# A change to a kernel

A Trainium2 kernel in Tile. Each change is traced through the code before it is run; then its result is given, and at the end why.

## The inputs

From the reference program:

~~~python
D_MODEL = 1024
BATCH = 1
SEQ = 1024
DEPTH = 1
CHUNK = 64
LEFT_CHUNKS = 8
BAND = (LEFT_CHUNKS + 1) * CHUNK
Q_BLOCK = 128
EPS = 1e-6
NEG = -1e30
A_HEADS = 8
A_HEAD_DIM = 64
A_WIDTH = A_HEADS * A_HEAD_DIM
REL_CLIP = 128
B_HEADS = 4
B_HEAD_DIM = 64
B_V_DIM = 2 * B_HEAD_DIM
B_QK_WIDTH = B_HEADS * 2 * B_HEAD_DIM
B_WIDTH = B_HEADS * B_V_DIM
T5_BUCKETS = 32
T5_MAX_DIST = 128
N_BRANCH = 2
D_FF = 2816
MIX_IN = 3 * A_WIDTH + 2 * B_QK_WIDTH + B_WIDTH + N_BRANCH * D_MODEL
SPLITS = list(np.cumsum([A_WIDTH, A_WIDTH, A_WIDTH, B_QK_WIDTH, B_QK_WIDTH, B_WIDTH]).tolist())
kernel_name = "hybrid_chunk_band_diff_attn_gated_macaron"
_drawn_inputs = setup_inputs
def setup_inputs(seed: int = 0) -> dict:
    key = jax.random.key(seed)
    ks = jax.random.split(key, 24)
    def dense(k, shape, fan_in):
        return jax.random.normal(k, shape, jnp.float32) * (fan_in ** -0.5)
    def gain(k, shape):
        return 1.0 + 0.05 * jax.random.normal(k, shape, jnp.float32)
    L = DEPTH
    return {
        "x": jax.random.normal(ks[0], (BATCH, SEQ, D_MODEL), jnp.float32),
        "ffn1_norm": gain(ks[1], (L, D_MODEL)),
        "ffn1_w_in": dense(ks[2], (L, D_MODEL, 2 * D_FF), D_MODEL),
        "ffn1_w_out": dense(ks[3], (L, D_FF, D_MODEL), D_FF),
        "mix_norm": gain(ks[4], (L, D_MODEL)),
        "w_mix_in": dense(ks[5], (L, D_MODEL, MIX_IN), D_MODEL),
        "b_gate": 0.02 * jax.random.normal(ks[6], (L, N_BRANCH * D_MODEL), jnp.float32),
        "rel_bias_a": 0.1 * jax.random.normal(ks[7], (L, A_HEADS, 2 * REL_CLIP + 1), jnp.float32),
        "lambda_q1": 0.1 * jax.random.normal(ks[8], (L, B_HEAD_DIM), jnp.float32),
        "lambda_k1": 0.1 * jax.random.normal(ks[9], (L, B_HEAD_DIM), jnp.float32),
        "lambda_q2": 0.1 * jax.random.normal(ks[10], (L, B_HEAD_DIM), jnp.float32),
        "lambda_k2": 0.1 * jax.random.normal(ks[11], (L, B_HEAD_DIM), jnp.float32),
        "subln_g": gain(ks[12], (L, B_V_DIM)),
        "t5_bias": 0.1 * jax.random.normal(ks[13], (B_HEADS, T5_BUCKETS), jnp.float32),
        "w_branch_a": dense(ks[14], (L, A_WIDTH, D_MODEL), A_WIDTH),
        "w_branch_b": dense(ks[15], (L, B_WIDTH, D_MODEL), B_WIDTH),
        "w_o": dense(ks[16], (L, D_MODEL, D_MODEL), D_MODEL),
        "ffn2_norm": gain(ks[17], (L, D_MODEL)),
        "ffn2_w_in": dense(ks[18], (L, D_MODEL, 2 * D_FF), D_MODEL),
        "ffn2_w_out": dense(ks[19], (L, D_FF, D_MODEL), D_FF),
        "final_norm": gain(ks[20], (D_MODEL,)),
    }
def setup_inputs(seed=0):
    import zlib
    import numpy as np
    out = dict(_drawn_inputs(seed))
    spreads = {}
    factors = {'b_gate': 8.0,
     'rel_bias_a': 8.0,
     'lambda_k1': 8.0,
     'lambda_q2': 8.0,
     'subln_g': 3.158,
     't5_bias': 2.675,
     'ffn2_norm': 3.146}
    for name, (base, spread) in spreads.items():
        noise = np.random.default_rng([zlib.crc32(name.encode()), seed]).standard_normal(out[name].shape)
        drawn = base * np.exp(spread * noise) if base else spread * noise
        out[name] = __import__('jax').numpy.asarray(drawn.astype(out[name].dtype))
    for name, factor in factors.items():
        out[name] = (out[name] * factor).astype(out[name].dtype)
    return out
~~~

## The kernel

This version passes the check below.

~~~python
import math
from contextlib import ExitStack
import concourse.bass as bass
import concourse.tile as tile
from concourse import mybir
from concourse.masks import make_identity
from concourse._compat import with_exitstack
F32 = mybir.dt.float32
F32R = mybir.dt.float32r
AF = mybir.ActivationFunctionType
ALU = mybir.AluOpType
PSUM = bass.MemoryType.PSUM
DRAM = bass.MemoryType.DRAM
P = 128
S = 1024
D = 1024
NT = S // P
KT = D // P
HALF = 512
FF = 2816
NF = FF // P
A_HEADS, A_DIM = 8, 64
B_HEADS, B_DIM = 4, 64
REL_CLIP = 128
EPS = 1e-6
BIG = 1e30
LAMBDA_INIT = 0.8 - 0.6 * math.exp(0.0)
QA, KA, VA, QB, KB, VB, GATE = 0, 512, 1024, 1536, 2048, 2560, 3072
T5_RUNS = [
    (-1023, -91, 15), (-90, -64, 14), (-63, -46, 13), (-45, -32, 12),
    (-31, -23, 11), (-22, -16, 10), (-15, -12, 9), (-11, -8, 8),
    (-7, -7, 7), (-6, -6, 6), (-5, -5, 5), (-4, -4, 4), (-3, -3, 3),
    (-2, -2, 2), (-1, -1, 1), (0, 0, 0), (1, 1, 17), (2, 2, 18), (3, 3, 19),
    (4, 4, 20), (5, 5, 21), (6, 6, 22), (7, 7, 23), (8, 11, 24),
    (12, 15, 25), (16, 22, 26), (23, 31, 27), (32, 45, 28), (46, 128, 29),
]
RAW, WU, TF, TT = 6, 20, 8, 3
EXJ = 4
RATE = (.5, .5, .5, .5)
WA = 640
EA = 768
WB = 1024
EB = 1152
@with_exitstack
def hybrid_layer_kernel(ctx, tc, x, ffn1_norm, ffn1_w_in, ffn1_w_out, mix_norm, w_mix_in,
                        b_gate, rel_bias_a, lambda_q1, lambda_k1, lambda_q2, lambda_k2,
                        subln_g, t5_bias, w_branch_a, w_branch_b, w_o, ffn2_norm,
                        ffn2_w_in, ffn2_w_out, final_norm, out):
    nc = tc.nc
    x, out = x[0], out[0]
    w_mix = w_mix_in[0]
    const = ctx.enter_context(tc.tile_pool(name="const", bufs=1))
    small = ctx.enter_context(tc.tile_pool(name="small", bufs=4))
    sb = ctx.enter_context(tc.tile_pool(name="sb", bufs=1))
    dram = ctx.enter_context(tc.tile_pool(name="dram", bufs=1, space=DRAM))
    def big(shape, name, dtype=F32R):
        return sb.tile(shape, dtype, tag="big", bufs=14, name=name)
    def raw_tile(shape, name="raw", dtype=F32):
        return sb.tile(shape, dtype, tag="raw", bufs=RAW, name=name)
    def unit(shape, name="unit"):
        return sb.tile(shape, F32R, tag="w", bufs=WU, name=name)
    def temp(shape, name="temp"):
        return sb.tile(shape, F32, tag="f", bufs=TF, name=name)
    def wtemp(shape, name, dtype=F32):
        return sb.tile(shape, dtype, tag="t", bufs=TT, name=name)
    def branch_unit(shape, name):
        return wtemp(shape, name, F32R)
    ident = const.tile([P, P], F32, name="ident")
    make_identity(nc, ident)
    junk = const.tile([P, HALF], mybir.dt.bfloat16, name="junk")
    neg_half = const.tile([P, 1], F32, name="neg_half")
    nc.vector.memset(neg_half, -0.5)
    def split(src, hi, lo, scale=None, on_pool=False):
        if scale is None:
            nc.scalar.copy(out=hi, in_=src)
        else:
            nc.scalar.activation(out=hi, in_=src, func=AF.Copy, scale=scale)
        h = hi.bitcast(F32)
        if scale is None:
            (nc.gpsimd if on_pool else nc.vector).tensor_tensor(out=lo, in0=src, in1=h, op=ALU.subtract)
        else:
            nc.vector.scalar_tensor_tensor(out=lo, in0=src, scalar=scale, in1=h,
                                           op0=ALU.mult, op1=ALU.subtract)
    def split_units(src, make=unit, on_pool=False):
        hi, lo = (make(list(src.shape), n) for n in ("whi", "wlo"))
        split(src, hi, lo, on_pool=on_pool)
        return hi, lo
    def add(out_, a, b, op=ALU.add):
        nc.vector.tensor_tensor(out=out_, in0=a, in1=b, op=op)
    def w_cols(w, c0, n, k0=0, nk=KT):
        return w.rearrange("(k p) f -> p k f", p=P)[:, k0:k0 + nk, c0:c0 + n]
    def load(src, tile_):
        nc.sync.dma_start(out=tile_, in_=src)
        return tile_
    def move(eng, dst, src):
        eng.dma_start(out=dst.bitcast(F32), in_=src.bitcast(F32))
    def mm3(ps, a, b, first, last):
        nc.tensor.matmul(ps, a[0], b[0], start=first, stop=False)
        nc.tensor.matmul(ps, a[0], b[1], start=False, stop=False)
        nc.tensor.matmul(ps, a[1], b[0], start=False, stop=last)
    def load_gain(g):
        t = sb.tile([P, D], F32, tag="gain", bufs=1, name="gain")
        nc.scalar.dma_start(out=t, in_=g.partition_broadcast(P))
        return t
    def rsqrt(v):
        r = small.tile([P, 1], F32, tag="r", name="r")
        nc.gpsimd.tensor_tensor(out=r, in0=v, in1=neg_half, op=ALU.pow)
        return r
    def rstd_row(xt):
        ssq = small.tile([P, 2], F32, tag="ssq", name="ssq")
        for d in range(2):
            nc.scalar.activation(out=junk, in_=xt[:, d * HALF:(d + 1) * HALF], func=AF.Square,
                                 scale=D ** -0.5, accum_out=ssq[:, d:d + 1])
        v = small.tile([P, 1], F32, tag="v", name="v")
        nc.vector.scalar_tensor_tensor(out=v, in0=ssq[:, 0:1], scalar=EPS, in1=ssq[:, 1:2],
                                       op0=ALU.add, op1=ALU.add)
        return rsqrt(v)
    PRODUCTS = (("A11", "B11"), ("A12", "B21"), ("S1", "T1"), ("S2", "T2"),
                ("S3", "T3"), ("S4", "B22"), ("A22", "N4"))
    U_OPS = tuple(a for a, _ in PRODUCTS)
    def new_u():
        return {n: tuple(big([P, 4, HALF], f"{n}{c}") for c in "hl") for n in U_OPS}
    def norm_pair(pr, xt, gain, u, ps):
        diag = []
        for h in range(2):
            r = rstd_row(xt[h])
            dg = small.tile([P, P], F32, tag="dg", bufs=3, name="dg")
            nc.vector.tensor_scalar(out=dg, in0=ident, scalar1=r, scalar2=None, op0=ALU.mult)
            diag.append(dg)
            for d in range(2):
                c = slice(d * HALF, (d + 1) * HALF)
                nc.gpsimd.tensor_tensor(out=xt[h][:, c], in0=xt[h][:, c], in1=gain[:, c], op=ALU.mult)
        c = slice(pr * P, (pr + 1) * P)
        def block(h, d):
            tr = ps.tile([P, 4, P], F32, tag="tr", bufs=2, name="tr")
            for k in range(4):
                nc.tensor.matmul(tr[:, k, :], xt[h][:, d * HALF + k * P:d * HALF + (k + 1) * P], diag[h],
                                 start=True, stop=True)
            return tr
        def put(name, src, on_pool=False):
            hi, lo = u[name]
            split(src, hi[:, :, c], lo[:, :, c], on_pool=on_pool)
        a21 = temp([P, 4, P], "a21")
        nc.scalar.copy(out=a21, in_=block(1, 0))
        a22 = block(1, 1)
        s1 = temp([P, 4, P], "s1")
        add(s1, a22, a21)
        put("A22", a22)
        a11 = block(0, 0)
        put("A11", a11)
        s2, s3, s4 = (temp([P, 4, P], f"s{n}") for n in (2, 3, 4))
        add(s2, s1, a11, ALU.subtract)
        add(s3, a11, a21, ALU.subtract)
        a12 = block(0, 1)
        put("A12", a12)
        add(s4, a12, s2, ALU.subtract)
        for n, s in (("S1", s1), ("S2", s2), ("S4", s4), ("S3", s3)):
            put(n, s, n in ("S4", "S3"))
    def weight_ops(blocks, shape, on_pool=()):
        t = {}
        def diff(name, a, b):
            t[name] = wtemp(shape, name)
            add(t[name], a, b, ALU.subtract)
            return t[name]
        def get(name):
            if name == "T1":
                diff("T1", blocks["B12"], blocks["B11"])
            elif name == "T2":
                diff("T2", blocks["B22"], t["T1"])
            elif name == "T3":
                diff("T3", blocks["B22"], blocks["B12"])
            elif name == "N4":
                diff("N4", blocks["B21"], t["T2"])
            return split_units(t[name] if name in t else blocks[name], on_pool=name in on_pool)
        return get
    class Combine:
        def __init__(self, ps, shape, sink):
            self.ps, self.shape, self.sink, self.held = ps, shape, sink, {}
        def acc(self):
            n = math.prod(self.shape[1:])
            full = self.ps.tile([P, HALF], F32, tag="mm", bufs=6, name="prod")[:, :n]
            return full if len(self.shape) == 2 else full.rearrange("p (a b) -> p a b", a=self.shape[1])
        def after(self, m, p):
            h = self.held
            if m == 0:
                h["u"] = temp(self.shape, "u")
                nc.scalar.copy(out=h["u"], in_=p)
            elif m == 1:
                c11 = temp(self.shape, "c11")
                add(c11, p, h["u"])
                self.sink(0, 0, c11)
            elif m == 2:
                h["p5"] = p
            elif m == 3:
                add(h["u"], p, h["u"])
                h["c12"] = temp(self.shape, "c12")
                add(h["c12"], h["p5"], h["u"])
            elif m == 4:
                add(h["u"], p, h["u"])
                c22 = temp(self.shape, "c22")
                add(c22, h["p5"], h["u"])
                self.sink(1, 1, c22)
            elif m == 5:
                add(h["c12"], p, h["c12"])
                self.sink(0, 1, h["c12"])
            else:
                add(h["u"], p, h["u"])
                self.sink(1, 0, h["u"])
    def strassen_t(w, c1, c2, u, ps, make_sink, pieces=1):
        r1, r2 = (load(w_cols(w, c, P), raw_tile([P, KT, P])) for c in (c1, c2))
        get = weight_ops({"B11": r1[:, :4], "B21": r1[:, 4:], "B12": r2[:, :4], "B22": r2[:, 4:]},
                         [P, 4, P], ("T3", "N4", "B22") if pieces > 1 else ())
        n = HALF // pieces
        ops = {}
        for piece in range(pieces):
            c = slice(piece * n, (piece + 1) * n)
            ch = Combine(ps, [P, n], make_sink(piece * n, n))
            for m, (an, bn) in enumerate(PRODUCTS):
                if piece == 0:
                    ops[bn] = get(bn)
                acc = ch.acc()
                for k in range(4):
                    mm3(acc, [v[:, k, :] for v in ops[bn]], [v[:, k, c] for v in u[an]], k == 0, k == 3)
                ch.after(m, acc)
    def ffn_in(w_in, u, ps, h_d, extra=None):
        silu = []
        for j in range(NF):
            if j == EXJ and extra:
                with tc.issue_after(silu[-1].ins):
                    extra(ps)
            def make_sink(c0, n, j=j):
                keep = {}
                def sink(th, blk, ap):
                    if blk == 0:
                        silu.append(nc.scalar.activation(out=ap, in_=ap, func=AF.Silu))
                    keep[th, blk] = ap
                    if (th, 0) in keep and (th, 1) in keep:
                        h = keep[th, 1]
                        nc.vector.tensor_tensor(out=h, in0=h, in1=keep[th, 0], op=ALU.mult)
                        nc.sync.dma_start(out=h_d[j][:, th * HALF + c0:th * HALF + c0 + n], in_=h)
                return sink
            strassen_t(w_in, j * P, FF + j * P, u, ps, make_sink, 2 if j == 0 else 1)
    def ffn_out(w_out, h_d, x_src, x_part, ps, finish):
        xu = [big([P, 2, D], "x", F32) for _ in range(NT // 2)]
        xs = [xu[t // 2][:, t % 2, :] for t in range(NT)]
        for t in range(NT):
            nc.scalar.dma_start(out=xs[t], in_=x_src[t])
        groups = [range(j, j + 2) for j in range(0, NF, 2)]
        for g, js in enumerate(groups):
            last = g == len(groups) - 1
            hs, ws = [], []
            for j in js:
                hr = load(h_d[j], raw_tile([P, S]))
                wr = load(w_out[j * P:(j + 1) * P, :], raw_tile([P, D]))
                hs.append([split_units(hr[:, c * HALF:(c + 1) * HALF]) for c in range(2)])
                ws.append([split_units(wr[:, c * HALF:(c + 1) * HALF]) for c in range(2)])
            for t in ([4, 0, 5, 1, 6, 2, 7, 3] if last else range(NT)):
                xt = xs[t]
                if last and x_part:
                    xt = load(x_part[t], raw_tile([P, D], "xt"))
                tc_ = slice((t % 4) * P, (t % 4 + 1) * P)
                for dh in range(2):
                    c = slice(dh * HALF, (dh + 1) * HALF)
                    po = ps.tile([P, HALF], F32, tag="mm", bufs=6, name="po")
                    for n in range(len(js)):
                        mm3(po, [v[:, tc_] for v in hs[n][t // 4]], ws[n][dh], n == 0, n == len(js) - 1)
                    nc.vector.scalar_tensor_tensor(out=xt[:, c], in0=po, scalar=0.5, in1=xt[:, c],
                                                   op0=ALU.mult, op1=ALU.add)
                if last:
                    finish(t, xt)
                elif x_part and g == len(groups) - 2:
                    nc.sync.dma_start(out=x_part[t], in_=xt)
    def drams(n, shape, name, dtype=F32):
        return [dram.tile(shape, dtype, name=f"{name}{i}") for i in range(n)]
    h_d = drams(NF, [P, S], "h")
    x_part = drams(NT, [P, D], "xp")
    x_mid = drams(NT, [P, D], "xm")
    x_mix = drams(NT, [P, D], "xx")
    q_d = drams(8, [2, P, S], "q", F32R)
    k_d = drams(8, [2, P, S], "k", F32R)
    v_d = drams(2, [S, 2 * HALF], "v", F32R)
    g_d = drams(2 * KT, [P, S], "g")
    ta_d = drams(KT, [P, S], "ta")
    diag_a = dram.tile([A_HEADS, P, EA], F32, name="diag_a")
    diag_b = dram.tile([B_HEADS, P, EB], F32, name="diag_b")
    rows = lambda a: [a[t * P:(t + 1) * P, :] for t in range(NT)]
    gsub = const.tile([P, 1], F32, name="gsub")
    bg = const.tile([P, 16], F32, name="bg")
    neg_lam = const.tile([P, 1], F32, name="neg_lam")
    lams = []
    def skewed(diag, h, length, p0, p1, c0, c1):
        return bass.AP(diag.tensor, diag.offset + h * P * length + P - 1 + p0 * (length - 1) + c0,
                       [[length - 1, p1 - p0], [1, c1 - c0]])
    def setup(ps):
        def stage(shape, name):
            return sb.tile(shape, F32, tag="gain", bufs=1, name=name)
        ea = stage([A_HEADS, EA], "ea")
        n_clip = EA - (2 * REL_CLIP + 1)
        nc.scalar.dma_start(out=ea[:, n_clip:], in_=rel_bias_a[0])
        nc.vector.tensor_scalar(out=ea[:, n_clip:], in0=ea[:, n_clip:], scalar1=-1.0, scalar2=None, op0=ALU.mult)
        nc.vector.tensor_copy(out=ea[:, :n_clip], in_=ea[:, n_clip:n_clip + 1].to_broadcast([A_HEADS, n_clip]))
        nc.scalar.dma_start(out=diag_a, in_=ea.unsqueeze(1).to_broadcast([A_HEADS, P, EA]))
        tb = small.tile([B_HEADS, 32], F32, tag="tb", bufs=1, name="tb")
        nc.scalar.dma_start(out=tb, in_=t5_bias)
        for e0, e1 in ((0, EB - HALF), (EB - HALF, EB)):
            eb = stage([B_HEADS, EB - HALF], "eb")
            for lo, hi, b in T5_RUNS:
                i0, i1 = max(lo + 1023, e0), min(hi + 1024, e1)
                if i0 < i1:
                    nc.vector.tensor_scalar(out=eb[:, i0 - e0:i1 - e0],
                                            in0=tb[:, b:b + 1].to_broadcast([B_HEADS, i1 - i0]),
                                            scalar1=-1.0, scalar2=None, op0=ALU.mult)
            nc.scalar.dma_start(out=diag_b[:, :, e0:e1],
                                in_=eb[:, :e1 - e0].unsqueeze(1).to_broadcast([B_HEADS, P, e1 - e0]))
        far = small.tile([64, 64], F32, tag="far", bufs=1, name="far")
        nc.vector.memset(far, BIG)
        for diag, heads, length, w in ((diag_a, A_HEADS, EA, WA), (diag_b, B_HEADS, EB, WB)):
            for h in range(heads):
                nc.gpsimd.dma_start(out=skewed(diag, h, length, 0, 64, w - 64, w), in_=far)
                if diag is diag_a:
                    nc.gpsimd.dma_start(out=skewed(diag, h, length, 64, P, 0, 64), in_=far)
        for q, k in ((lambda_q1, lambda_k1), (lambda_q2, lambda_k2)):
            qk = []
            for v in (q, k):
                vt = small.tile([P, B_DIM], F32, tag="lv", bufs=2, name="lv")
                nc.scalar.dma_start(out=vt, in_=v[0].partition_broadcast(P))
                qk.append(vt)
            dot = small.tile([P, 1], F32, tag="dot", name="dot")
            nc.vector.tensor_tensor_reduce(out=qk[0], in0=qk[0], in1=qk[1], scale=1.0, scalar=0.0,
                                           op0=ALU.mult, op1=ALU.add, accum_out=dot)
            lams.append(dot)
        nc.scalar.dma_start(out=gsub, in_=subln_g[0].rearrange("(p o) -> p o", o=1))
        nc.vector.tensor_scalar(out=gsub, in0=gsub, scalar1=1.0 - LAMBDA_INIT, scalar2=None, op0=ALU.mult)
        bg_rows = stage([16, P], "bg_rows")
        nc.scalar.dma_start(out=bg_rows, in_=b_gate[0].rearrange("(j p) -> j p", p=P))
        trb = ps.tile([P, 4, P], F32, tag="tr", bufs=2, name="trb")
        nc.tensor.transpose(trb[:, 0, :16], bg_rows, ident[:16, :16])
        nc.vector.tensor_copy(out=bg, in_=trb[:, 0, :16])
    with tc.tile_pool(name="ps1", bufs=1, space=PSUM) as ps:
        u = new_u()
        for pr in range(4):
            xt = [raw_tile([P, D], "xt") for _ in range(2)]
            for h in range(2):
                load(rows(x)[pr + 4 * h], xt[h])
            if pr == 0:
                gain = load_gain(ffn1_norm[0])
            norm_pair(pr, xt, gain, u, ps)
        ffn_in(ffn1_w_in[0], u, ps, h_d, setup)
        gain = load_gain(mix_norm[0])
        u2 = {}
        pair = {}
        def finish1(t, xt):
            if not u2:
                u2.update(new_u())
            nc.sync.dma_start(out=x_mid[t], in_=xt)
            pair[t // 4] = xt
            if t < 4:
                norm_pair(t, [pair[0], pair[1]], gain, u2, ps)
        ffn_out(ffn1_w_out[0], h_d, rows(x), x_part, ps, finish1)
        def project_v(br, c0):
            rw = [load(w_cols(w_mix, c0, HALF, 2 * r, 2), raw_tile([P, 2, HALF])) for r in range(4)]
            gets = [weight_ops({"B11": rw[q][:, :, :256], "B12": rw[q][:, :, 256:],
                                "B21": rw[2 + q][:, :, :256], "B22": rw[2 + q][:, :, 256:]},
                               [P, 2, 256]) for q in range(2)]
            def make_sink(a):
                def sink(th, blk, ap):
                    for s in range(2):
                        o = sb.tile([P, HALF], F32R, tag="f", bufs=TF, name="vo")
                        if br == 0:
                            hi = bass.AP(o.tensor, o.offset, [o.ap[0], [256, 2], [192, 2], [1, 64]])
                            lo = bass.AP(o.tensor, o[:, 64:65].offset, [o.ap[0], [256, 2], [64, 2], [1, 64]])
                            src = ap[:, s, :].rearrange("p (a b d) -> p a b d", a=2, b=2)
                        else:
                            hi, lo = (o.rearrange("p (h c d) -> p h c d", h=2, c=2)[:, :, c, :] for c in range(2))
                            src = ap[:, s, :].rearrange("p (h d) -> p h d", h=2)
                        split(src, hi, lo)
                        t = 4 * th + 2 * a + s
                        move(nc.sync, v_d[br][t * P:(t + 1) * P, blk * HALF:(blk + 1) * HALF], o)
                return sink
            ch = [Combine(ps, [P, 2, 256], make_sink(a)) for a in range(2)]
            for ms in ((0, 1, 2), (3, 4), (5, 6)):
                ops = {}
                for a in range(2):
                    for m in ms:
                        an, bn = PRODUCTS[m]
                        if a == 0:
                            ops[m] = [g(bn) for g in gets]
                        acc = ch[a].acc()
                        for s in range(2):
                            c = slice((2 * a + s) * P, (2 * a + s + 1) * P)
                            for k in range(4):
                                mm3(acc[:, s, :], [v[:, k, c] for v in u2[an]],
                                    [v[:, k % 2, :] for v in ops[m][k // 2]], k == 0, k == 3)
                        ch[a].after(m, acc)
        def qk_sink(n):
            def make_sink(c0, w):
                def sink(th, blk, ap):
                    hi = sb.tile([P, w], F32R, tag="f", bufs=TF, name="qkh")
                    lo = ap.bitcast(F32R)
                    split(ap, hi, ap, scale=-0.125 if blk == 0 else None)
                    for c, v in enumerate((hi, lo)):
                        move(nc.sync, (k_d if blk else q_d)[n][c, :, th * HALF + c0:th * HALF + c0 + w], v)
                return sink
            return make_sink
        def gate_sink(j):
            def make_sink(c0, w):
                def sink(th, blk, ap):
                    nc.scalar.activation(out=ap, in_=ap, func=AF.Sigmoid, bias=bg[:, KT * blk + j:KT * blk + j + 1])
                    nc.sync.dma_start(out=g_d[KT * blk + j][:, th * HALF + c0:th * HALF + c0 + w], in_=ap)
                return sink
            return make_sink
        for n in range(8):
            q0, k0 = (QA, KA) if n < 4 else (QB, KB)
            strassen_t(w_mix, q0 + (n % 4) * P, k0 + (n % 4) * P, u2, ps, qk_sink(n), 1 if n else 2)
            if n < 2:
                project_v(n, (VA, VB)[n])
        for j in range(KT):
            strassen_t(w_mix, GATE + j * P, GATE + D + j * P, u2, ps, gate_sink(j))
    ys = []
    with tc.tile_pool(name="ps2", bufs=1, space=PSUM) as ps:
        e1, e2 = (small.tile([P, 1], F32, tag="le", bufs=2, name="le") for _ in range(2))
        nc.scalar.activation(out=e1, in_=lams[0], func=AF.Exp)
        nc.scalar.activation(out=e2, in_=lams[1], func=AF.Exp)
        nc.vector.tensor_tensor(out=e2, in0=e2, in1=e1, op=ALU.subtract)
        nc.vector.tensor_scalar(out=neg_lam, in0=e2, scalar1=-LAMBDA_INIT, scalar2=None, op0=ALU.add)
        def load_qkv(n):
            qs, ks = big([P, 2, S], "qs"), big([P, 2, S], "ks")
            for h in range(2):
                for c in range(2):
                    half = slice(64 * (h ^ c), 64 * (h ^ c) + 64)
                    move(nc.sync, qs[half, h, :], q_d[n][c, 64 * h:64 * h + 64, :])
            for c in range(2):
                move(nc.sync, ks[64 * c:64 * c + 64], k_d[n][0].rearrange("(h p) s -> p h s", p=64))
            kl = big([P, 2, S], "kl")
            move(nc.sync, kl[:, 0, :], k_d[n][1])
            vt = big([P, NT, 256], "vt")
            move(nc.sync, vt, v_d[n // 4].rearrange("(t p) c -> p t c", p=P)[:, :, (n % 4) * 256:(n % 4 + 1) * 256])
            return qs, ks, kl, vt
        def scores(qkv, h, i, k0, w):
            qs, ks, kl, _ = qkv
            n = 1 if w <= HALF else 2
            wc = w // n
            sc = ps.tile([P, 2, HALF], F32, tag="sc", bufs=2, name="sc")
            r, c = slice(64 * h, 64 * h + 64), slice(i * P, (i + 1) * P)
            for m in range(n):
                kc = slice(k0 + m * wc, k0 + (m + 1) * wc)
                nc.tensor.matmul(sc[:, m, :wc], qs[:, h, c], ks[:, h, kc], start=True, stop=False)
                nc.tensor.matmul(sc[:, m, :wc], qs[r, h, c], kl[r, 0, kc], start=False, stop=True)
            return sc[:, :n, :wc], n
        def softmax(sc, n, nb, dst, rs):
            mn = small.tile([P, 1], F32, tag="mn", name="mn")
            d3 = dst.rearrange("p (n w) -> p n w", n=n)
            nc.vector.tensor_tensor_reduce(out=d3, in0=sc, in1=nb.rearrange("p (n w) -> p n w", n=n),
                                           scale=1.0, scalar=3e38, op0=ALU.add, op1=ALU.min, accum_out=mn)
            nc.scalar.activation(out=dst, in_=dst, func=AF.Exp, bias=mn, scale=-1.0, accum_out=rs)
        def transpose_p(blocks):
            pt = ps.tile([P, 4, P], F32, tag="pt", bufs=2, name="pt")
            for b, p in enumerate(blocks):
                nc.tensor.transpose(pt[:, b, :], p, ident)
            return split_units(pt[:, :len(blocks), :].rearrange("p b q -> p (b q)"))
        def bias_rows(dst, diag, h, length, w):
            nc.sync.dma_start(out=dst, in_=skewed(diag, h, length, 0, P, 0, w))
        def run(jobs, filler=None):
            live = []
            for step, job in enumerate(list(jobs) + [None] * 4):
                for g in [job] + live[::-1] if job else live[::-1]:
                    next(g, None)
                live = (live + [job] if job else live)[-4:]
        def jobs_a(pr):
            ctx_ = {}
            def job(sb_, h):
                if not ctx_:
                    ctx_["qkv"] = load_qkv(pr)
                    ctx_["y"] = big([P, 2, S], "y")
                    ys.append(ctx_["y"])
                    ctx_["nb"] = big([P, 2, S], "nb", F32)
                    for hh in range(2):
                        bias_rows(ctx_["nb"][:, hh, :WA], diag_a, 2 * pr + hh, EA, WA)
                qkv, y, nb = (ctx_[n] for n in ("qkv", "y", "nb"))
                vt = qkv[3]
                i0, i1 = 2 * sb_, 2 * sb_ + 1
                first = [max(0, i - 4) for i in (i0, i1)]
                slots = [(kb, s) for kb in range(first[1], i0 + 1) for s in range(2)]
                if first[0] < first[1]:
                    slots.append((first[0], 0))
                slots.append((i1, 1))
                pms = []
                for s, i in enumerate((i0, i1)):
                    w = (i - first[s] + 1) * P
                    sc, n = scores(qkv, h, i, first[s] * P, w)
                    pm = raw_tile([P, D], "pm")[:, :w]
                    rs = small.tile([P, 1], F32, tag="rs", name="rs")
                    softmax(sc, n, nb[:, h, WA - w:WA], pm, rs)
                    ri = small.tile([P, 1], F32, tag="ri", name="ri")
                    nc.vector.reciprocal(out=ri, in_=rs)
                    nc.gpsimd.tensor_tensor(out=pm, in0=pm, in1=ri.to_broadcast([P, w]), op=ALU.mult)
                    pms.append(pm)
                yield
                yield
                pts = []
                for u0 in range(0, len(slots), 4):
                    pts.append(transpose_p([pms[s][:, (kb - first[s]) * P:(kb - first[s] + 1) * P]
                                            for kb, s in slots[u0:u0 + 4]]))
                yield
                pv = ps.tile([P, 256], F32, tag="pv", bufs=2, name="pv")
                b = 0
                while b < len(slots):
                    kb, s = slots[b]
                    nq = 2 if b + 1 < len(slots) and slots[b + 1][0] == kb else 1
                    o = (b % 4) * P
                    for c in range(2):
                        nc.tensor.matmul(pv[:, s * P:(s + nq) * P], vt[:, kb, 128 * h:128 * h + 128],
                                         pts[b // 4][c][:, o:o + nq * P], start=(b == 0 and c == 0),
                                         stop=(b + nq == len(slots) and c == 1))
                    b += nq
                if h == 0:
                    ctx_["ysum"] = temp([P, 256], "ysum")
                ysum = ctx_["ysum"]
                rh, rl = slice(64 * h, 64 * h + 64), slice(64 - 64 * h, 128 - 64 * h)
                nc.scalar.copy(out=ysum[rh, :], in_=pv[rl, :])
                nc.vector.tensor_tensor(out=ysum[rh, :], in0=pv[rh, :], in1=ysum[rh, :], op=ALU.add)
                if h == 1:
                    c = slice(sb_ * 256, (sb_ + 1) * 256)
                    split(ysum, y[:, 0, c], y[:, 1, c], on_pool=True)
            return [job(sb_, h) for sb_ in range(4) for h in range(2)]
        def branch_a():
            for jj in range(KT // 2):
                wr = load(w_cols(w_branch_a[0], jj * 256, 256, 0, 4), sb.tile([P, 4, 256], F32, tag="gain", bufs=1, name="wa"))
                for j in (2 * jj, 2 * jj + 1):
                    w = split_units(wr[:, :, (j % 2) * P:(j % 2 + 1) * P], branch_unit)
                    for n in range(2):
                        c = slice(n * HALF, (n + 1) * HALF)
                        gl = load(g_d[j][:, c], temp([P, HALF], "gl"))
                        pb = ps.tile([P, HALF], F32, tag="pv", bufs=2, name="pb")
                        for k in range(4):
                            mm3(pb, [v[:, k, :] for v in w], [ys[k][:, v, c] for v in range(2)], k == 0, k == 3)
                        nc.vector.tensor_tensor(out=gl, in0=pb, in1=gl, op=ALU.mult)
                        nc.sync.dma_start(out=ta_d[j][:, c], in_=gl)
                        yield
        def jobs_b(hb, filler):
            ctx_ = {}
            def job(i):
                if not ctx_:
                    ctx_["qkv"] = load_qkv(4 + hb)
                    ctx_["y"] = big([P, 2, S], "y")
                    ys.append(ctx_["y"])
                    ctx_["nb"] = ctx_["qkv"][2][:, 1, :].bitcast(F32)
                    bias_rows(ctx_["nb"], diag_b, hb, EB, WB)
                qkv, y, nb = (ctx_[n] for n in ("qkv", "y", "nb"))
                vt = qkv[3]
                w = (i + 1) * P
                pr, rs = [], []
                for r in range(2):
                    sc, n = scores(qkv, r, i, 0, w)
                    pm = raw_tile([P, WB], "pm")[:, :w]
                    s_ = small.tile([P, 1], F32, tag="rs", name="rs")
                    softmax(sc, n, nb[:, WB - w:], pm, s_)
                    pr.append(pm)
                    rs.append(s_)
                r1, r2 = (small.tile([P, 1], F32, tag="ri", name="ri") for _ in range(2))
                nc.vector.reciprocal(out=r1, in_=rs[0])
                nc.vector.reciprocal(out=r2, in_=rs[1])
                nc.vector.scalar_tensor_tensor(out=r2, in0=r2, scalar=neg_lam, in1=rs[0],
                                               op0=ALU.mult, op1=ALU.mult)
                nc.scalar.activation(out=pr[1], in_=pr[1], func=AF.Copy, scale=r2)
                nc.gpsimd.tensor_tensor(out=pr[0], in0=pr[0], in1=pr[1], op=ALU.add)
                yield
                yield
                pts = []
                for b0 in range(0, i + 1, 4):
                    pts.append(transpose_p([pr[0][:, b * P:(b + 1) * P] for b in range(b0, min(b0 + 4, i + 1))]))
                due[0] += RATE[hb]
                while due[0] >= 1:
                    due[0] -= 1
                    next(filler, None)
                yield
                pv = ps.tile([P, 256], F32, tag="pv", bufs=2, name="pv")
                for kb in range(i + 1):
                    c = slice((kb % 4) * P, (kb % 4 + 1) * P)
                    pt = pts[kb // 4]
                    nc.tensor.matmul(pv, pt[0][:, c], vt[:, kb, :], start=kb == 0, stop=False)
                    nc.tensor.matmul(pv[:, 0:P], pt[1][:, c], vt[:, kb, 0:P], start=False, stop=kb == i)
                o1 = temp([P, P], "o1")
                nc.scalar.activation(out=o1, in_=pv[:, P:], func=AF.Copy, scale=r1)
                nc.vector.scalar_tensor_tensor(out=o1, in0=pv[:, 0:P], scalar=r1, in1=o1,
                                               op0=ALU.mult, op1=ALU.add)
                sq = temp([P, P], "sq")
                v = small.tile([P, 1], F32, tag="v", name="v")
                nc.vector.tensor_tensor_reduce(out=sq, in0=o1, in1=o1, scale=1.0 / P, scalar=EPS,
                                               op0=ALU.mult, op1=ALU.add, accum_out=v)
                dg = small.tile([P, P], F32, tag="dg", bufs=3, name="dg")
                nc.gpsimd.tensor_tensor(out=dg, in0=ident, in1=rsqrt(v).to_broadcast([P, P]), op=ALU.mult)
                yield
                tr = ps.tile([P, 4, P], F32, tag="pt", bufs=2, name="try")
                nc.tensor.matmul(tr[:, 0, :], o1, dg, start=True, stop=True)
                c = slice(i * P, (i + 1) * P)
                split(tr[:, 0, :], y[:, 0, c], y[:, 1, c], scale=gsub)
            return [job(i) for i in range(NT)]
        jobs = []
        for pr in range(4):
            jobs += jobs_a(pr)
        filler = branch_a()
        due = [0]
        for hb in range(4):
            jobs += jobs_b(hb, filler)
        run(jobs)
        for _ in filler:
            pass
    with tc.tile_pool(name="ps3", bufs=1, space=PSUM) as ps:
        def cols(v, g):
            return v.rearrange("p (h c) -> p h c", h=2)[:, :, g * 256:(g + 1) * 256]
        m0 = [big([P, 4, HALF], f"m0{c}") for c in "hlhl"]
        m1 = [big([P, 4, HALF], f"m0{c}") for c in "hlhl"]
        ms = [[], []]
        for jj in range(KT // 2):
            wr = load(w_cols(w_branch_b[0], jj * 256, 256, 0, 4), raw_tile([P, 4, 256]))
            for j in (2 * jj, 2 * jj + 1):
                w = split_units(wr[:, :, (j % 2) * P:(j % 2 + 1) * P], branch_unit)
                for g in range(2):
                    gl = load(cols(g_d[KT + j], g), temp([P, 2, 256], "gl"))
                    ta = load(cols(ta_d[j], g), temp([P, 2, 256], "tA"))
                    pb = ps.tile([P, HALF], F32, tag="mm", bufs=6, name="pb").rearrange("p (h c) -> p h c", h=2)
                    for k in range(4):
                        mm3(pb, [v[:, k, :] for v in w], [cols(ys[4 + k][:, v, :], g) for v in range(2)],
                            k == 0, k == 3)
                    nc.vector.tensor_tensor(out=gl, in0=pb, in1=gl, op=ALU.mult)
                    nc.vector.tensor_tensor(out=gl, in0=gl, in1=ta, op=ALU.add)
                    m = ([m0[2 * (j // 4) + c][:, j % 4, :] for c in range(2)] if g == 0 else
                         [m1[2 * (j // 4) + c][:, j % 4, :] for c in range(2)])
                    split(gl.rearrange("p h c -> p (h c)"), *m)
                    ms[g].append(m)
        gain = load_gain(ffn2_norm[0])
        u3 = None
        for g in range(2):
            toks = [2 * g + 4, 2 * g, 2 * g + 5, 2 * g + 1]
            xt = {t: load(x_mid[t], raw_tile([P, D], "xt")) for t in toks}
            for dh in range(2):
                c = slice(dh * HALF, (dh + 1) * HALF)
                for group in ([toks] if (g, dh) != (1, 1) else [toks[:2], toks[2:]]):
                    po = {t: ps.tile([P, HALF], F32, tag="mm", bufs=6, name="po") for t in group}
                    for k in range(KT):
                        w = split_units(load(w_o[0][k * P:(k + 1) * P, c], wtemp([P, HALF], "wr")))
                        for t in group:
                            n = 2 * (t // 4) + t % 2
                            mm3(po[t], [v[:, n * P:(n + 1) * P] for v in ms[g][k]], w, k == 0, k == KT - 1)
                    for t in group:
                        nc.vector.tensor_tensor(out=xt[t][:, c], in0=po[t], in1=xt[t][:, c], op=ALU.add)
                        if dh == 1:
                            nc.sync.dma_start(out=x_mix[t], in_=xt[t])
                            if t < 4:
                                if u3 is None:
                                    u3 = new_u()
                                norm_pair(t, [xt[t], xt[t + 4]], gain, u3, ps)
        ffn_in(ffn2_w_in[0], u3, ps, h_d)
        gain_f = load_gain(final_norm)
        def finish2(t, xt):
            o = raw_tile([P, D], "o")
            r = rstd_row(xt)
            for d in range(2):
                c = slice(d * HALF, (d + 1) * HALF)
                nc.vector.scalar_tensor_tensor(out=o[:, c], in0=xt[:, c], scalar=r, in1=gain_f[:, c],
                                               op0=ALU.mult, op1=ALU.mult)
                nc.sync.dma_start(out=out[t * P:(t + 1) * P, c], in_=o[:, c])
        ffn_out(ffn2_w_out[0], h_d, x_mix, None, ps, finish2)
_INS = ['x', 'ffn1_norm', 'ffn1_w_in', 'ffn1_w_out', 'mix_norm', 'w_mix_in', 'b_gate', 'rel_bias_a',
        'lambda_q1', 'lambda_k1', 'lambda_q2', 'lambda_k2', 'subln_g', 't5_bias', 'w_branch_a',
        'w_branch_b', 'w_o', 'ffn2_norm', 'ffn2_w_in', 'ffn2_w_out', 'final_norm']
_OUTS = [((1, S, D), 'float32')]
def kernel(**inputs):
    import numpy as _np
    import concourse.bacc as _bacc
    import concourse.tile as _tile
    from concourse import mybir as _mybir
    from concourse.bass_utils import run_bass_kernel_spmd as _run
    nc = _bacc.Bacc("TRN2", target_bir_lowering=False, num_devices=1)
    arrays, args = {}, []
    for name in _INS:
        a = _np.ascontiguousarray(inputs[name])
        arrays[f"in_{name}_dram"] = a
        args.append(nc.dram_tensor(f"in_{name}_dram", a.shape, _mybir.dt.from_np(a.dtype), kind="ExternalInput").ap())
    for i, (shape, dtype) in enumerate(_OUTS):
        dt = _mybir.dt.from_np(_np.dtype(dtype))
        args.append(nc.dram_tensor(f"out_{i}_dram", shape, dt, kind="ExternalOutput").ap())
    with _tile.TileContext(nc, schedule_with_timeline_sim=True) as tc:
        hybrid_layer_kernel(tc, *args)
    r = _run(nc, [arrays], core_ids=[0])
    got = tuple(r.results[0][f"out_{i}_dram"] for i in range(len(_OUTS)))
    return got[0]
~~~

## The check

Each version is built for the chip and then run in the instruction-level simulator with its race detector on. The run must end, and the outputs must be finite and agree with the reference within bounds. A version can fail by a data race, a semaphore race, a deadlock, NaN or inf, wrong values, a read of memory that it has not written, or a refusal by the build. The simulator fills memory that was never written with NaN and refuses most reads of bytes that still belong to an earlier tile. Tile gives a tile its slot at its first write; tiles of one tag take their slots in the order in which the code first writes them, while other ready work may be reordered; a deadlock over slots is found when the kernel is built.

## Change 1, to the kernel above

~~~diff
--- before.py
+++ after.py
@@ -35,7 +35,8 @@
     (12, 15, 25), (16, 22, 26), (23, 31, 27), (32, 45, 28), (46, 128, 29),
 ]
 RAW, WU, TF, TT = 6, 20, 8, 3
-EXJ = 4
+SPARE = ("T3", "N4", "B22")
+POS1, POS2, POS3 = 1,3,1
 RATE = (.5, .5, .5, .5)
 WA = 640
 EA = 768
@@ -120,7 +121,7 @@
     U_OPS = tuple(a for a, _ in PRODUCTS)
     def new_u():
         return {n: tuple(big([P, 4, HALF], f"{n}{c}") for c in "hl") for n in U_OPS}
-    def norm_pair(pr, xt, gain, u, ps):
+    def norm_pair(pr, xt, gain, u, ps, on_vector=False):
         diag = []
         for h in range(2):
             r = rstd_row(xt[h])
@@ -129,7 +130,8 @@
             diag.append(dg)
             for d in range(2):
                 c = slice(d * HALF, (d + 1) * HALF)
-                nc.gpsimd.tensor_tensor(out=xt[h][:, c], in0=xt[h][:, c], in1=gain[:, c], op=ALU.mult)
+                (nc.vector if on_vector else nc.gpsimd).tensor_tensor(
+                    out=xt[h][:, c], in0=xt[h][:, c], in1=gain[:, c], op=ALU.mult)
         c = slice(pr * P, (pr + 1) * P)
         def block(h, d):
             tr = ps.tile([P, 4, P], F32, tag="tr", bufs=2, name="tr")
@@ -206,10 +208,11 @@
             else:
                 add(h["u"], p, h["u"])
                 self.sink(1, 0, h["u"])
-    def strassen_t(w, c1, c2, u, ps, make_sink, pieces=1):
+    def weights(w, c1, c2, on_pool=()):
         r1, r2 = (load(w_cols(w, c, P), raw_tile([P, KT, P])) for c in (c1, c2))
-        get = weight_ops({"B11": r1[:, :4], "B21": r1[:, 4:], "B12": r2[:, :4], "B22": r2[:, 4:]},
-                         [P, 4, P], ("T3", "N4", "B22") if pieces > 1 else ())
+        return weight_ops({"B11": r1[:, :4], "B21": r1[:, 4:], "B12": r2[:, :4], "B22": r2[:, 4:]},
+                          [P, 4, P], on_pool)
+    def strassen_t(get, u, ps, make_sink, pieces=1):
         n = HALF // pieces
         ops = {}
         for piece in range(pieces):
@@ -222,10 +225,15 @@
                 for k in range(4):
                     mm3(acc, [v[:, k, :] for v in ops[bn]], [v[:, k, c] for v in u[an]], k == 0, k == 3)
                 ch.after(m, acc)
+            if piece < pieces - 1:
+                yield
+    def run_all(gen):
+        for _ in gen:
+            pass
     def ffn_in(w_in, u, ps, h_d, extra=None):
         silu = []
         for j in range(NF):
-            if j == EXJ and extra:
+            if j == 4 and extra:
                 with tc.issue_after(silu[-1].ins):
                     extra(ps)
             def make_sink(c0, n, j=j):
@@ -239,7 +247,7 @@
                         nc.vector.tensor_tensor(out=h, in0=h, in1=keep[th, 0], op=ALU.mult)
                         nc.sync.dma_start(out=h_d[j][:, th * HALF + c0:th * HALF + c0 + n], in_=h)
                 return sink
-            strassen_t(w_in, j * P, FF + j * P, u, ps, make_sink, 2 if j == 0 else 1)
+            yield from strassen_t(weights(w_in, j * P, FF + j * P, () if j else SPARE), u, ps, make_sink, 1 if j else 2)
     def ffn_out(w_out, h_d, x_src, x_part, ps, finish):
         xu = [big([P, 2, D], "x", F32) for _ in range(NT // 2)]
         xs = [xu[t // 2][:, t % 2, :] for t in range(NT)]
@@ -338,25 +346,18 @@
         nc.vector.tensor_copy(out=bg, in_=trb[:, 0, :16])
     with tc.tile_pool(name="ps1", bufs=1, space=PSUM) as ps:
         u = new_u()
+        ffn1 = ffn_in(ffn1_w_in[0], u, ps, h_d, setup)
         for pr in range(4):
             xt = [raw_tile([P, D], "xt") for _ in range(2)]
             for h in range(2):
                 load(rows(x)[pr + 4 * h], xt[h])
             if pr == 0:
                 gain = load_gain(ffn1_norm[0])
-            norm_pair(pr, xt, gain, u, ps)
-        ffn_in(ffn1_w_in[0], u, ps, h_d, setup)
-        gain = load_gain(mix_norm[0])
+            norm_pair(pr, xt, gain, u, ps, pr == 0)
+            if pr == POS1:
+                next(ffn1)
+        run_all(ffn1)
         u2 = {}
-        pair = {}
-        def finish1(t, xt):
-            if not u2:
-                u2.update(new_u())
-            nc.sync.dma_start(out=x_mid[t], in_=xt)
-            pair[t // 4] = xt
-            if t < 4:
-                norm_pair(t, [pair[0], pair[1]], gain, u2, ps)
-        ffn_out(ffn1_w_out[0], h_d, rows(x), x_part, ps, finish1)
         def project_v(br, c0):
             rw = [load(w_cols(w_mix, c0, HALF, 2 * r, 2), raw_tile([P, 2, HALF])) for r in range(4)]
             gets = [weight_ops({"B11": rw[q][:, :, :256], "B12": rw[q][:, :, 256:],
@@ -409,13 +410,29 @@
                     nc.sync.dma_start(out=g_d[KT * blk + j][:, th * HALF + c0:th * HALF + c0 + w], in_=ap)
                 return sink
             return make_sink
-        for n in range(8):
-            q0, k0 = (QA, KA) if n < 4 else (QB, KB)
-            strassen_t(w_mix, q0 + (n % 4) * P, k0 + (n % 4) * P, u2, ps, qk_sink(n), 1 if n else 2)
-            if n < 2:
-                project_v(n, (VA, VB)[n])
-        for j in range(KT):
-            strassen_t(w_mix, GATE + j * P, GATE + D + j * P, u2, ps, gate_sink(j))
+        def mixer_in():
+            for n in range(8):
+                q0, k0 = (QA, KA) if n < 4 else (QB, KB)
+                yield from strassen_t(weights(w_mix, q0 + (n % 4) * P, k0 + (n % 4) * P, () if n else SPARE),
+                           u2, ps, qk_sink(n), 1 if n else 2)
+                if n < 2:
+                    project_v(n, (VA, VB)[n])
+            for j in range(KT):
+                yield from strassen_t(weights(w_mix, GATE + j * P, GATE + D + j * P), u2, ps, gate_sink(j))
+        gain = load_gain(mix_norm[0])
+        pair = {}
+        def finish1(t, xt):
+            if not u2:
+                u2.update(new_u())
+            nc.sync.dma_start(out=x_mid[t], in_=xt)
+            pair[t // 4] = xt
+            if t < 4:
+                norm_pair(t, [pair[0], pair[1]], gain, u2, ps)
+                if t == POS2:
+                    next(mix)
+        mix = mixer_in()
+        ffn_out(ffn1_w_out[0], h_d, rows(x), x_part, ps, finish1)
+        run_all(mix)
     ys = []
     with tc.tile_pool(name="ps2", bufs=1, space=PSUM) as ps:
         e1, e2 = (small.tile([P, 1], F32, tag="le", bufs=2, name="le") for _ in range(2))
@@ -562,8 +579,8 @@
                 nc.vector.reciprocal(out=r2, in_=rs[1])
                 nc.vector.scalar_tensor_tensor(out=r2, in0=r2, scalar=neg_lam, in1=rs[0],
                                                op0=ALU.mult, op1=ALU.mult)
-                nc.scalar.activation(out=pr[1], in_=pr[1], func=AF.Copy, scale=r2)
-                nc.gpsimd.tensor_tensor(out=pr[0], in0=pr[0], in1=pr[1], op=ALU.add)
+                nc.vector.scalar_tensor_tensor(out=pr[0], in0=pr[1], scalar=r2, in1=pr[0],
+                                               op0=ALU.mult, op1=ALU.add)
                 yield
                 yield
                 pts = []
@@ -582,8 +599,9 @@
                     nc.tensor.matmul(pv[:, 0:P], pt[1][:, c], vt[:, kb, 0:P], start=False, stop=kb == i)
                 o1 = temp([P, P], "o1")
                 nc.scalar.activation(out=o1, in_=pv[:, P:], func=AF.Copy, scale=r1)
-                nc.vector.scalar_tensor_tensor(out=o1, in0=pv[:, 0:P], scalar=r1, in1=o1,
-                                               op0=ALU.mult, op1=ALU.add)
+                o2 = temp([P, P], "o2")
+                nc.scalar.activation(out=o2, in_=pv[:, :P], func=AF.Copy, scale=r1)
+                nc.gpsimd.tensor_tensor(out=o1, in0=o1, in1=o2, op=ALU.add)
                 sq = temp([P, P], "sq")
                 v = small.tile([P, 1], F32, tag="v", name="v")
                 nc.vector.tensor_tensor_reduce(out=sq, in0=o1, in1=o1, scale=1.0 / P, scalar=EPS,
@@ -610,7 +628,6 @@
         def cols(v, g):
             return v.rearrange("p (h c) -> p h c", h=2)[:, :, g * 256:(g + 1) * 256]
         m0 = [big([P, 4, HALF], f"m0{c}") for c in "hlhl"]
-        m1 = [big([P, 4, HALF], f"m0{c}") for c in "hlhl"]
         ms = [[], []]
         for jj in range(KT // 2):
             wr = load(w_cols(w_branch_b[0], jj * 256, 256, 0, 4), raw_tile([P, 4, 256]))
@@ -624,13 +641,17 @@
                         mm3(pb, [v[:, k, :] for v in w], [cols(ys[4 + k][:, v, :], g) for v in range(2)],
                             k == 0, k == 3)
                     nc.vector.tensor_tensor(out=gl, in0=pb, in1=gl, op=ALU.mult)
-                    nc.vector.tensor_tensor(out=gl, in0=gl, in1=ta, op=ALU.add)
-                    m = ([m0[2 * (j // 4) + c][:, j % 4, :] for c in range(2)] if g == 0 else
-                         [m1[2 * (j // 4) + c][:, j % 4, :] for c in range(2)])
-                    split(gl.rearrange("p h c -> p (h c)"), *m)
+                    if g == 0:
+                        nc.vector.tensor_tensor(out=gl, in0=gl, in1=ta, op=ALU.add)
+                        m = [m0[2 * (j // 4) + c][:, j % 4, :] for c in range(2)]
+                        split(gl.rearrange("p h c -> p (h c)"), *m)
+                    else:
+                        m = sb.tile([P, HALF], F32, tag="w", bufs=WU, name="m1")
+                        nc.vector.tensor_tensor(out=m.rearrange("p (h c) -> p h c", h=2), in0=gl, in1=ta, op=ALU.add)
                     ms[g].append(m)
         gain = load_gain(ffn2_norm[0])
-        u3 = None
+        u3 = {}
+        ffn2 = ffn_in(ffn2_w_in[0], u3, ps, h_d)
         for g in range(2):
             toks = [2 * g + 4, 2 * g, 2 * g + 5, 2 * g + 1]
             xt = {t: load(x_mid[t], raw_tile([P, D], "xt")) for t in toks}
@@ -640,18 +661,21 @@
                     po = {t: ps.tile([P, HALF], F32, tag="mm", bufs=6, name="po") for t in group}
                     for k in range(KT):
                         w = split_units(load(w_o[0][k * P:(k + 1) * P, c], wtemp([P, HALF], "wr")))
+                        m = ms[g][k] if g == 0 else split_units(ms[g][k])
                         for t in group:
                             n = 2 * (t // 4) + t % 2
-                            mm3(po[t], [v[:, n * P:(n + 1) * P] for v in ms[g][k]], w, k == 0, k == KT - 1)
+                            mm3(po[t], [v[:, n * P:(n + 1) * P] for v in m], w, k == 0, k == KT - 1)
                     for t in group:
                         nc.vector.tensor_tensor(out=xt[t][:, c], in0=po[t], in1=xt[t][:, c], op=ALU.add)
                         if dh == 1:
                             nc.sync.dma_start(out=x_mix[t], in_=xt[t])
                             if t < 4:
-                                if u3 is None:
-                                    u3 = new_u()
+                                if not u3:
+                                    u3.update(new_u())
                                 norm_pair(t, [xt[t], xt[t + 4]], gain, u3, ps)
-        ffn_in(ffn2_w_in[0], u3, ps, h_d)
+                                if t == POS3:
+                                    next(ffn2)
+        run_all(ffn2)
         gain_f = load_gain(final_norm)
         def finish2(t, xt):
             o = raw_tile([P, D], "o")
~~~

### Trace

**Step 1. The diff, hunk by hunk.**
- Constants: `EXJ` goes (now a literal 4); `SPARE` and `POS1, POS2, POS3 = 1,3,1` arrive. The tag sizes `RAW, WU, TF, TT = 6, 20, 8, 3` stay.
- `norm_pair` gains `on_vector`, choosing VectorE for the gain product.
- `weights` is split from `strassen_t`, which becomes a generator that yields between pieces; `run_all` drains one.
- `ffn_in` becomes a generator.
- ps1: `ffn1` is advanced at `pr == 1`, the mixer at `t == 3` inside `finish1`.
- ps2: in `jobs_b` the combination of `pr` becomes one VectorE instruction; `o1` is formed from two ScalarE copies and a GpSimd add, with a new `o2` in tag "f".
- ps3: `m1` leaves tag "big"; each is a float32 tile of tag "w", split again at every use; `ffn2` is advanced at `t == 1`.

**Step 2. Are any generators left undriven, or names unbound?**
`strassen_t` is called in `ffn_in` and twice in `mixer_in`, each with `yield from`. `ffn1` ends in `run_all(ffn1)`, `mix` in `run_all(mix)`, `ffn2` in `run_all(ffn2)`. `mix = mixer_in()` precedes the `ffn_out` call whose `finish1` does `next(mix)`. `u3 = {}` is passed to `ffn_in` and filled in place by `u3.update(new_u())`, before `next(ffn2)`. All bodies run and all names are bound.

**Step 3. Does `ffn1` read columns of `u` that are not yet written?**
With pieces = 2, n = 256, so piece 0 reads columns 0 to 255. `norm_pair(pr)` writes `slice(pr * P, (pr + 1) * P)`: pr 0 gives 0 to 127, pr 1 gives 128 to 255. The advance follows pr 1. Piece 1 runs after pr 3. The data is there.

Slots: 14 units of "w" stay held through the yield; the later `norm_pair` calls allocate no "w" tile, and 14 ≤ 20. Raw tiles: four `xt` and two weight tiles make 6; the `xt` of pr 2 wait for pr 0's, whose readers come earlier. That closes.

**Step 4. Is the mixer's early start safe?**
The last group's order is `[4, 0, 5, 1, 6, 2, 7, 3]`, so t = 3 is the final token tile, and all four column blocks of `u2` precede `next(mix)`. The last group of `ffn_out` holds 2·2·2 = 8 units in `hs` and 8 in `ws`, 16 in all. Their final matmuls are issued for t = 7 and t = 3, before the mixer's first unit, and none of them needs a mixer unit. So they release, and the mixer's 14 fit in 20. Closed by the order list.

**Step 5. Are the new ps2 instructions legal?**
`nc.vector.scalar_tensor_tensor(out=pr[0], in0=pr[1], scalar=r2, in1=pr[0]...)` has SBUF operands starting at partition 0, and its output coincides with in1 element for element. The value is pr0 + r2·pr1, as before. For `o1`, ScalarE reads both halves of `pv`, and the GpSimd add reads only `o1` and `o2` in SBUF; the Trainium skill's PSUM page forbids GpSimd any PSUM access, and there is none.

Tag "f" now takes `o1`, `o2`, `sq` and at most one `gl` per step. An `o1` is last read one step later, by the `tr` matmul, so under two steps' worth, at most eight, is live. No stall there.

**Step 6. Does tag "big" still fit in ps3?**
`m0` holds 4. `u3` takes 14 at the first `norm_pair` of g = 0, which follows all of g = 0's matmuls on `m0`; `ys` is finished by then. Without the old `m1`, demand here falls.

**Step 7. Who holds tag "w" in ps3?**
The loop over j = 0 to 7 with g = 1 allocates `m = sb.tile([P, HALF], F32, tag="w", bufs=WU, name="m1")`, and `ms[1]` ends with 8 tiles. `branch_unit` uses tag "t", so nothing else holds "w" there. Each of the 8 is read by `split_units(ms[g][k])` with g = 1, at dh = 0 and again in both groups at dh = 1. None is released before the last of those reads. So 12 slots of 20 remain.

In g = 0, each k takes two units for `w` and releases them after the four tokens' matmuls. That turns over within 12, provided slots come from whatever is free. The unchanged code shows they do: each retained `y` in tag "big" outlives many later tiles of that tag, with 6 "big" tiles per head pair in 14 slots.

**Step 8. What happens at `next(ffn2)`?**
At g = 0, dh = 1, t = 1, column blocks 0 and 1 of `u3` exist, so the data for piece 0 is sound. For each of seven products, `ops[bn] = get(bn)` calls `split_units`, two units of "w" each:

| m | weights | units held | with the 8 `m1` |
|---|---|---|---|
| 0 | B11 | 2 | 10 |
| 3 | T2 | 8 | 16 |
| 5 | B22 | 12 | 20 |
| 6 | N4 | 14 | 22 |

Can a unit be released after its piece 0 matmuls? No: piece 1 calls `mm3(acc, [v[:, k, :] for v in ops[bn]], ...)` with the same `ops`, so all remain held until piece 1. After B22 the 20 slots are full, and N4's `whi` has no slot.

**Step 9. Can reordered work free a slot?**
Two holders exist.

The `m1` tiles are freed by g = 1's splits. Those splits write new "w" units, which come after N4's in code order, and tiles of one tag are first written in that order. So the splits wait for N4's units.

The 12 weight units are freed by piece 1, whose matmuls read `v[:, k, 256:512]` of `u3`. Those columns come from `norm_pair` for t = 2 and 3, in g = 1, after `po` has been summed from the `m` and `w` units of g = 1. These are again "w" tiles behind N4.

Both routes return to N4's `whi`. Could the six spare units of step 3's arithmetic help? No: 20 − 14 = 6 is smaller than the 8 held. The cycle does not depend on timing.

**Step 10. Weighing.**
Steps 2 to 6 leave no wrong values, illegal operand or early read. Steps 7 to 9 give a cycle over the slots of tag "w" that every schedule meets: 8 + 14 = 22 tiles for 20 slots, with each release behind the blocked allocation. Slot deadlocks are found when the kernel is built, so this precedes any simulated fault. The forecast is a deadlock.

Verdict before the run: it deadlocks (chance of passing: 3 in 100).

### Result

The version deadlocked.

~~~text
DeadlockException: Deadlock detected!
Tile gain_18823 (needed by I-18824, InstDMACopy from kernel.py::104) is waiting for a slot of tag 'gain' (without tag= or offset=, a tile's tag is its name) of pool 'sb' (bufs=1); all of that tag's slots are held by gain_14380.
Tile wr_15049 (needed by I-15050, InstDMACopy from kernel.py::94) is waiting for a slot of tag 't' of pool 'sb' (bufs=3); all of that tag's slots are held by N4_14970, wr_15005, wr_15027.
Tile whi_14972 (needed by I-14974, InstTensorCopy from kernel.py::76) is waiting for a slot of tag 'w' of pool 'sb' (bufs=20); all of that tag's slots are held by m1_14057, m1_14102, m1_14149, m1_14194, m1_14241, m1_14286, m1_14333, m1_14378, whi_14848, whi_14867, whi_14889, whi_14908, whi_14930, whi_14950, wlo_14849, wlo_14868, wlo_14890, wlo_14909, wlo_14931, wlo_14951.
Tile x_18825 (needed by I-18829, InstDMACopy from kernel.py::255) is waiting for a slot of tag 'big' of pool 'sb' (bufs=14); all of that tag's slots are held by A11h_14694, A11l_14695, A12h_14696, A12l_14697, A22h_14706, A22l_14707, S1h_14698, S1l_14699, S2h_14700, S2l_14701, S3h_14702, S3l_14703, S4h_14704, S4l_14705.
Tile raw_15843 (needed by I-15844, InstDMACopy from kernel.py::94) is waiting for a slot of tag 'raw' (without tag= or offset=, a tile's tag is its name) of pool 'sb' (bufs=6); all of that tag's slots are held by raw_15694, raw_15696, xt_14993, xt_14995, xt_14997, xt_14999.
If the tiles on a line above must be live at the same time, raise bufs= for their tag or give some of them another tag.
  line 708, in kernel: with _tile.TileContext(nc, schedule_with_timeline_sim=True) as tc:
~~~

## Trying a fix

Steps 8 and 9 found it: 8 `m1` tiles plus 12 weight units hold all 20 slots of "w", and `whi_14972`, N4's unit, has none. The `m1` tiles can leave "w": 14 units plus four per `k` then need 18. DRAM is chosen because "f" has only eight slots.

~~~diff
--- before.py
+++ after.py
@@ -642,11 +642,11 @@
                             k == 0, k == 3)
                     nc.vector.tensor_tensor(out=gl, in0=pb, in1=gl, op=ALU.mult)
+                    nc.vector.tensor_tensor(out=gl, in0=gl, in1=ta, op=ALU.add)
                     if g == 0:
-                        nc.vector.tensor_tensor(out=gl, in0=gl, in1=ta, op=ALU.add)
                         m = [m0[2 * (j // 4) + c][:, j % 4, :] for c in range(2)]
                         split(gl.rearrange("p h c -> p (h c)"), *m)
                     else:
-                        m = sb.tile([P, HALF], F32, tag="w", bufs=WU, name="m1")
-                        nc.vector.tensor_tensor(out=m.rearrange("p (h c) -> p h c", h=2), in0=gl, in1=ta, op=ALU.add)
+                        m = dram.tile([P, HALF], F32, name=f"m1{j}")
+                        nc.sync.dma_start(out=m, in_=gl.rearrange("p h c -> p (h c)"))
                     ms[g].append(m)
         gain = load_gain(ffn2_norm[0])
@@ -662,5 +662,5 @@
                     for k in range(KT):
                         w = split_units(load(w_o[0][k * P:(k + 1) * P, c], wtemp([P, HALF], "wr")))
-                        m = ms[g][k] if g == 0 else split_units(ms[g][k])
+                        m = ms[g][k] if g == 0 else split_units(load(ms[g][k], temp([P, HALF], "m1")))
                         for t in group:
                             n = 2 * (t // 4) + t % 2
~~~

The early piece keeps 14 units of "w", and each `k` of g = 1 adds two for `w` and two for `m`, so 18 of 20 suffice. Piece 0 has used up its "f", "t", "raw" and PSUM tiles before g = 1 begins, so executing in code order always frees the next slot. The new risk is the DRAM round trip, whose float32 store and load Tile orders as for `ta_d`. SBUF totals stay the same. A pass is likely. Chance of passing: 88 in 100.

The patched version passed the check.

The run confirms that the build now finds slots in every tag and that the outputs agree; the patched version was not run on a chip. The patch cures the fault and keeps `next(ffn2)` at `t == 1`. It gives up keeping `m1` in SBUF: eight stores, and 24 loads because each of the eight is read in three groups. The need for 18 slots in code order is counted from the code, not shown by the run; units of a later `k` may be written early into the other two.

## Why change 1 failed

The deciding rule is in the check's text: tiles of one tag are first written in code order. A unit that comes later in the code therefore cannot be written ahead of a blocked one, even if its own write would lead to a release.

Before the change, `m1` lay in "big" as split pairs, and `ffn_in` was called after the whole loop over g. Its 14 units then followed every "w" unit of g = 1.

On a chip. The build stops while the instructions are being ordered, so no program exists and nothing reaches a chip.

The trace in hindsight. Steps 7 to 9 decided it and hold: the retained `m1` tiles, the 14 units kept across the pieces, and both releases behind N4. The result bears out step 9, that reordered work frees no slot. The patched version keeps the advance at t = 1 and passes, so the data argument of step 8 holds as well. Steps 3 to 5 concern the early `ffn1`, the mixer at t = 3 and the new `o2`, which the patched version keeps and which pass in it.

To carry over. When a change parks long-lived tiles in a rotating tag and also starts a generator early that keeps its operands across a yield, add both sets against `bufs`, then check whether the work that frees either must first write a later tile of that tag.
